# A change to a kernel

A Trainium2 kernel in Tile for eight cores. Each change is traced through the code before it is run; then its result is given, and at the end why.

## The inputs

From the reference program:

~~~python
D_MODEL = 1024
BATCH = 1
SEQ = 2048
DEPTH = 1
MIX_WIDTH = D_MODEL
FOURIER_WIDTH = MIX_WIDTH // 2
FOURIER_GROUPS = 8
FOURIER_GROUP_DIM = FOURIER_WIDTH // FOURIER_GROUPS
HYENA_WIDTH = MIX_WIDTH - FOURIER_WIDTH
HYENA_ORDER = 2
SHORT_CONV = 3
POS_BANDS = 16
POS_EMB_DIM = 1 + 2 * POS_BANDS
FILTER_HIDDEN = 64
FILTER_INNER_LAYERS = 2
N_DIRECTIONS = 2
IN_WIDTH = FOURIER_WIDTH + (HYENA_ORDER + 1) * HYENA_WIDTH
D_FF = 4 * D_MODEL
DECAY_TARGET = 1e-2
FAST_DECAY_PCT = 0.3
SLOW_DECAY_PCT = 1.5
MAX_DECAY = math.log(DECAY_TARGET) / FAST_DECAY_PCT
MIN_DECAY = math.log(DECAY_TARGET) / SLOW_DECAY_PCT
EPS = 1e-5
kernel_name = 'hybrid_fnet_hyena_parallel_block'
_drawn_inputs = setup_float32
def setup_float32(seed: int = 0) -> dict:
    key = jax.random.key(0)
    ks = jax.random.split(key, 20)
    f32 = jnp.float32
    def nrm(k, shape, scale):
        return jax.random.normal(k, shape, f32) * scale
    def gain(k, shape):
        return 1.0 + 0.02 * jax.random.normal(k, shape, f32)
    return {
        'x': jax.random.normal(ks[0], (BATCH, SEQ, D_MODEL), f32),
        'g_mix': gain(ks[1], (DEPTH, D_MODEL)),
        'w_in': nrm(ks[2], (DEPTH, D_MODEL, IN_WIDTH), D_MODEL ** -0.5),
        'conv_w': nrm(ks[3], (DEPTH, SHORT_CONV, (HYENA_ORDER + 1) * HYENA_WIDTH), SHORT_CONV ** -0.5),
        'conv_b': nrm(ks[4], (DEPTH, (HYENA_ORDER + 1) * HYENA_WIDTH), 0.01),
        'filt_w0': nrm(ks[5], (DEPTH, POS_EMB_DIM, FILTER_HIDDEN), POS_EMB_DIM ** -0.5),
        'filt_b0': nrm(ks[6], (DEPTH, FILTER_HIDDEN), 0.1),
        'filt_w_inner': nrm(ks[7], (DEPTH, FILTER_INNER_LAYERS, FILTER_HIDDEN, FILTER_HIDDEN), FILTER_HIDDEN ** -0.5),
        'filt_b_inner': nrm(ks[8], (DEPTH, FILTER_INNER_LAYERS, FILTER_HIDDEN), 0.1),
        'filt_freq': gain(ks[9], (DEPTH, FILTER_HIDDEN)),
        'filt_w_out': nrm(ks[10], (DEPTH, FILTER_HIDDEN, HYENA_ORDER * N_DIRECTIONS * HYENA_WIDTH), FILTER_HIDDEN ** -0.5),
        'long_d': nrm(ks[11], (DEPTH, HYENA_ORDER, HYENA_WIDTH), 0.1),
        'g_fourier': gain(ks[12], (DEPTH, FOURIER_WIDTH)),
        'g_hyena': gain(ks[13], (DEPTH, HYENA_WIDTH)),
        'w_out': nrm(ks[14], (DEPTH, MIX_WIDTH, D_MODEL), MIX_WIDTH ** -0.5),
        'g_mlp': gain(ks[15], (DEPTH, D_MODEL)),
        'w_fc1': nrm(ks[16], (DEPTH, D_MODEL, D_FF), D_MODEL ** -0.5),
        'w_fc2': nrm(ks[17], (DEPTH, D_FF, D_MODEL), D_FF ** -0.5),
        'g_final': gain(ks[18], (D_MODEL,)),
    }
def setup_float32(seed=0):
    import zlib
    import numpy as np
    out = dict(_drawn_inputs(seed))
    spreads = {}
    factors = {'g_fourier': 5.386, 'g_hyena': 5.459, 'g_mlp': 3.789, 'g_final': 2.909}
    for name, (base, spread) in spreads.items():
        noise = np.random.default_rng([zlib.crc32(name.encode()), seed]).standard_normal(out[name].shape)
        drawn = base * np.exp(spread * noise) if base else spread * noise
        out[name] = __import__('jax').numpy.asarray(drawn.astype(out[name].dtype))
    for name, factor in factors.items():
        out[name] = (out[name] * factor).astype(out[name].dtype)
    return out
def setup_inputs():
    return {k: jnp.asarray(v).astype(jnp.bfloat16) for k, v in setup_float32(0).items()}
~~~

## The kernel

This version passes the check below.

~~~python
import math
import numpy as np
import concourse.bass as bass
from concourse import mybir
BF = mybir.dt.bfloat16
F16 = mybir.dt.float16
F32 = mybir.dt.float32
ACTF = mybir.ActivationFunctionType
ALU = mybir.AluOpType
GROUPS = [list(range(8))]
CORES = ("core_a", "core_b", "hbm")
MAGIC = 12582912.0
EPS = 1e-5
WARM = 9
def input_shard_spec():
    return {
        "x": (None, CORES, None),
        "long_d": (None, None, CORES),
    }
def _block8(m):
    out = np.zeros((16, 8, 16, 8), np.float64)
    for c in range(8):
        out[:, c, :, c] = m
    return out.reshape(128, 128)
def _tables():
    n1 = np.arange(128)
    n2 = np.arange(16)
    k1 = np.arange(128)
    kk = k1 + 0.5
    ri = lambda z: np.concatenate([z.real, z.imag], axis=1)
    E = np.exp(-2j * np.pi * np.outer(n1, kk) / 256)
    Er = -np.exp(-2j * np.pi * np.outer(255 - n1, kk) / 256)
    tw = np.repeat(np.exp(-2j * np.pi * np.outer(n2, kk) / 4096), 8, axis=0)
    f16 = np.exp(-2j * np.pi * np.outer(n2, n2) / 16)
    C, S = _block8(f16.real), _block8(-f16.imag)
    G = 2.0**-5
    E2 = np.exp(-2j * np.pi * np.outer(n1, k1) / 128)
    tw2 = np.repeat(np.exp(-2j * np.pi * np.outer(n2, k1) / 2048), 8, axis=0)
    def two(a, b, za=None, zb=None):
        a, b = a.copy(), b.copy().reshape(128, 16, 8)[:, :, ::-1].reshape(128, 128)
        rows = np.arange(128) % 8 == 0
        if za:
            a[rows] = 0
        if zb:
            b[rows] = 0
        return np.concatenate([a, b], axis=1)
    gen = [two(C, C), two(S, S), two(C, -C), two(-S, S)]
    spec = [two(C, C, zb=1), two(S, S, zb=1)]
    a, b = two(C, C, za=1), two(C, -C)
    rows = (np.arange(128) % 8 == 0)[:, None]
    cspr, cspi = two(-S, S).copy(), two(C, -C).copy()
    lo = np.arange(256)[None, :] < 128
    cspr = np.where(rows, np.where(lo, 0.0, two(C, C)), cspr)
    cspi = np.where(rows, np.where(lo, 0.0, two(S, S)), cspi)
    spec += [cspi, cspr]
    cols = [ri(E), ri(Er), tw.real, tw.imag, C, S, -S,
            np.concatenate([C, S], 1) * G, np.concatenate([-S, C], 1) * G,
            ri(E2), tw2.real, tw2.imag, *gen, *spec]
    names = ["E", "Er", "twr", "twi", "C", "S", "mS", "Ya", "Yb", "E2", "t2r", "t2i",
             "g0", "g1", "g2", "g3", "s0", "s1", "s2", "s3"]
    offs, o = {}, 0
    for n, c in zip(names, cols):
        offs[n] = (o, c.shape[1])
        o += c.shape[1]
    cA = np.concatenate(cols, axis=1).astype(np.float16)
    en = []
    for s in range(16):
        z = np.exp(2j * np.pi * np.outer(kk, 16 * n1 + s) / 4096) * 2.0**-6
        en += [z.real, -z.imag]
    eN = np.concatenate(en, axis=1).astype(np.float16)
    m = np.arange(64)
    D = np.zeros((64, 64))
    for s in range(64):
        D[:, s] = np.cos(2 * np.pi * m * s / 64) if s <= 32 else np.sin(2 * np.pi * m * (s - 32) / 64)
    D /= math.sqrt(2048 * 64)
    l = 2048
    pos = np.arange(l, dtype=np.float32)
    t = pos / np.float32(l - 1)
    bands = np.linspace(1e-4, 15, 16, dtype=np.float32)
    ang = (np.float32(2.0 * np.pi) * pos / np.float32(l))[:, None] * bands[None, :]
    z = np.concatenate([t[:, None], np.cos(ang), -np.sin(ang)], axis=-1)
    zt = np.zeros((128, 8, 128), np.float32)
    zz = z.reshape(128, 16, 33)
    for h in range(2):
        zt[64 * h:64 * h + 33] = zz[:, 8 * h:8 * h + 8, :].transpose(2, 1, 0)
    zt = zt.reshape(128, 1024).astype(np.float16)
    dmin, dmax = math.log(1e-2) / 1.5, math.log(1e-2) / 0.3
    delta = np.abs(np.linspace(dmin, dmax, 512)).reshape(8, 64)
    jf = 16 * n1[:, None] + n2[None, :]
    jb = np.where(n2[None, :] == 0, 16 * (n1[:, None] + 1), 16 * n1[:, None] + 16 - n2[None, :])
    dec = np.stack([np.exp(-(j / 2047.0)[None, :, :, None] * delta[:, None, None, :]) for j in (jf, jb)], axis=2)
    dec = dec.reshape(8, 128, 2, 16, 8, 8).transpose(0, 1, 2, 4, 3, 5).reshape(8, 128, 2 * 1024).astype(np.float16)
    oc = np.arange(128)
    sel = (oc[:, None] % 8 == oc[None, :] % 8).astype(np.float32)
    f32s = sel
    return cA, offs, eN, D.astype(np.float32), zt, dec, f32s
def _ap(base, off, dims):
    return bass.AP(base.tensor, base.offset + off, [list(base.ap[0])] + [list(d) for d in dims])
def kernel(tc, ins, outs):
    import ml_dtypes
    nc = tc.nc
    V, A, G, T, SY = nc.vector, nc.scalar, nc.gpsimd, nc.tensor, nc.sync
    out = outs[0]
    cA_np, offs, eN_np, D_np, zt_np, dec_np, sel_np = _tables()
    idn_np = np.zeros((128, 320), np.float32)
    idn_np[:, :128] = np.eye(128)
    idn_np[:64, 128:192] = D_np
    idn_np[:, 192:320] = sel_np
    idn_np = idn_np.astype(ml_dtypes.bfloat16)
    NA = cA_np.shape[1]
    NA1 = offs["Ya"][0]
    d_cA = nc.inline_tensor(cA_np, name="c_a")
    d_eN = nc.inline_tensor(eN_np, name="c_en")
    d_id = nc.inline_tensor(idn_np, name="c_id")
    d_zt = nc.inline_tensor(zt_np, name="c_zt")
    d_dec = nc.inline_tensor(dec_np, name="c_dec")
    with tc.sbuf_pool(name="pers", bufs=1) as PP, tc.psum_pool(name="ps", bufs=4) as PS:
        def bank(name, tag, dt=F32, n=512):
            return PS.tile([128, n], dt, name=name, tag={"c":"a"}.get(tag, tag), bufs={"a": 3, "b": 5, "c": 3}[tag])
        x = PP.tile([128, 2, 1024], BF, name="x")
        yT = PP.tile([128, 8, 2, 128], BF, name="yT")
        xT = PP.tile([128, 8, 2, 128], BF, name="xT", tag="hT")
        ident = PP.tile([128, 320], BF, name="ident")
        gv = PP.tile([128, 3, 8], BF, name="gv")
        gvf = PP.tile([128, 3, 8], F32, name="gvf")
        st = PP.tile([128, 40], F32, name="st")
        wout = PP.tile([128, 8, 1024], BF, name="wout", tag="w16")
        x1 = PP.tile([128, 2, 1024], F32, name="x1")
        big = lambda n: PP.tile([128, 8192], BF, name=n, tag="w1", bufs=4)
        mhalf = PP.tile([128, 16], F32, name="mhalf")
        gate = PP.tile([1, 64], BF, name="gate")
        G.memset(mhalf[:], -0.5)
        epst = PP.tile([128, 1], F32, name="epst")
        G.memset(epst[:], EPS)
        A.activation(st[:, 39:40], mhalf[:, 0:1], ACTF.Sin)
        def rstd(dst, src, n):
            G.tensor_scalar(out=dst, in0=src, scalar1=1.0 / n, scalar2=EPS, op0=ALU.mult, op1=ALU.add)
            G.tensor_tensor(out=dst, in0=dst, in1=mhalf[:, 0:dst.shape[-1]], op=ALU.pow)
        def rstd_act(dst, src, n):
            A.activation(dst, src, ACTF.Sqrt, scale=1.0 / n, bias=epst[:, 0:1])
            V.reciprocal(out=dst, in_=dst)
        FPC = tc.sbuf_pool(name="front", bufs=1)
        FP = FPC.__enter__()
        cA = FP.tile([128, NA], F16, name="cA")
        eN = FP.tile([128, 32, 128], F16, name="eN")
        ct = lambda n: cA[:, offs[n][0]:offs[n][0] + offs[n][1]]
        winA, winB = big("winA"), big("winB")
        e1 = big("e1")
        Hk = [e1[:, 0:2048], e1[:, 2048:4096]]
        dec = e1[:, 4096:6144].bitcast(F16)
        zt = e1[:, 6144:7168].bitcast(F16)
        e2 = big("e2")
        srcs = [e2[:, 0:2048], e2[:, 2048:4096]]
        fu = e2[:, 4096:6144].bitcast(F32)
        fr = e2[:, 6144:8192].bitcast(F32)
        W0 = FP.tile([128, 3, 128], BF, name="W0")
        fb = FP.tile([128, 4], BF, name="fb")
        fbf = FP.tile([128, 8], F32, name="fbf")
        wos = FP.tile([64, 4, 64], BF, name="wos")
        wo = FP.tile([128, 2, 2, 2, 64], BF, name="wo")
        ldv = FP.tile([8, 16], BF, name="ldv")
        ldf = FP.tile([128, 16], F32, name="ldf")
        cwr = FP.tile([128, 256], BF, name="cwr")
        cwf = FP.tile([128, 8], F32, name="cwf")
        brow = FP.tile([128, 256], BF, name="brow")
        ones = FP.tile([128, 128], BF, name="ones")
        f32s = FP.tile([128, 128], F32, name="f32s")
        RT = FP.tile([128, 2, 3, 128], BF, name="RT")
        H = FP.tile([128, 8, 130], F16, name="H")
        H0 = FP.tile([128, 128], F16, name="H0")
        Pt = [FP.tile([128, 2052], BF, name=f"Pt{i}") for i in range(2)]
        wi = ins["w_in"][0]
        xs = FP.tile([128, 2, 1024], BF, name="xs", tag="sq", bufs=2)
        dg = FP.tile([128, 2, 128], F16, name="dg")
        G.memset(W0[:], 0.0)
        SY.dma_start(out=x[:], in_=ins["x"][0].rearrange("(p two) d -> p two d", two=2))
        SY.dma_start(out=W0[0:33, 0, 0:64], in_=ins["filt_w0"][0])
        SY.dma_start(out=zt, in_=d_zt[:, :])
        SY.dma_start(out=W0[0:64, 1:3, 0:64], in_=ins["filt_w_inner"][0].rearrange("j a b -> a j b"))
        SY.dma_start(out=fb[0:64, 0:1], in_=ins["filt_b0"][0].unsqueeze(1))
        SY.dma_start(out=fb[0:64, 1:3], in_=ins["filt_b_inner"][0].rearrange("j a -> a j"))
        SY.dma_start(out=fb[0:64, 3:4], in_=ins["filt_freq"][0].unsqueeze(1))
        SY.dma_start(out=ident[:], in_=d_id[:, :])
        SY.dma_start(out=gv[:, 0], in_=ins["g_mix"][0].rearrange("(k p) -> p k", p=128))
        def load_win(win, col):
            for t, c in col:
                for q in range(4):
                    SY.dma_start(out=win[:].rearrange("p (k t c) -> p k t c", k=8, t=2)[:, 2 * q:2 * q + 2, t],
                                 in_=wi[q * 256:(q + 1) * 256, c:c + 512].rearrange("(k p) c -> p k c", p=128))
        load_win(winA, ((1, 1536), (0, 512)))
        SY.dma_start(out=cA[:, 0:NA1], in_=d_cA[:, 0:NA1])
        load_win(winB, ((0, 0), (1, 1024)))
        SY.dma_start(out=cA[:, NA1:NA], in_=d_cA[:, NA1:NA])
        SY.dma_start(out=gv[:, 1], in_=ins["g_mlp"][0].rearrange("(k p) -> p k", p=128))
        SY.dma_start(out=gv[:, 2, 0:4], in_=ins["g_fourier"][0].rearrange("(k p) -> p k", p=128))
        SY.dma_start(out=gv[:, 2, 4:8], in_=ins["g_hyena"][0].rearrange("(k p) -> p k", p=128))
        pid = G.partition_id()
        G.memset(wo[:], 0.0)
        G.memset(brow[:], 0.0)
        G.memset(cwr[:], 0.0)
        own = bass.ds(pid * 64, 64)
        G.dma_start(out=wos[:], in_=ins["filt_w_out"][0].rearrange("a (e c) -> a e c", c=512)[:, :, own])
        cws = ins["conv_w"][0].rearrange("j (t c) -> j t c", t=3)
        cbs = ins["conv_b"].rearrange("o (t c) -> o t c", t=3)
        def rest_pool():
            G.dma_start(out=dec, in_=d_dec[bass.ds(pid, 1)].rearrange("o p f -> (o p) f"))
            G.dma_start(out=cwr[0:3, 0:128].rearrange("j (t c) -> j t c", t=2), in_=cws[:, 0::2, own])
            G.dma_start(out=cwr[0:3, 192:256], in_=cws[:, 1, own])
            G.dma_start(out=brow[0:1, 0:128].rearrange("j (t c) -> j t c", t=2), in_=cbs[:, 0::2, own])
            G.dma_start(out=brow[0:1, 192:256], in_=cbs[:, 1, own])
            G.dma_start(out=ldv[:], in_=ins["long_d"][0].rearrange("o (g c) -> c (o g)", c=8))
            G.memset(ones[:], 1.0)
            G.memset(ldf[:], 0.0)
            G.memset(RT[:, 1], 0.0)
            G.memset(H[:, :, 128:130], 0.0)
            G.memset(H0[:], 0.0)
            for i in range(2):
                G.memset(Pt[i][:, 0:2], 0.0)
                G.memset(Pt[i][:, 2050:2052], 0.0)
        def exchange(dst, src, pat):
            with tc.collective(replica_groups=GROUPS, shared_outs=[dst], sems=1) as cc:
                (recv,) = cc.sems
                inc = cc.remote_dma_broadcast_einops(dst, src, remote_sem=recv, rearrange=pat)
                cc.wait_inc(recv, inc, acquire=[dst])
        def send(i):
            dstP = Pt[i][:, 2:2050].rearrange("p (r f) -> p r f", r=8)
            exchange(dstP, srcs[i].rearrange("p (s f) -> p s f", s=8), "R p S f -> S p R f")
        def mm_in(i, t, j, k, out_):
            c0 = k * 1024 + t * 512 + j * 128
            T.matmul(out_, lhsT=(winA, winB)[i][:, c0:c0 + 128], rhs=xT[:, k].rearrange("p b q -> p (b q)"), start=(k == 0), stop=(k == 7))
        def evac_in(i, t, j, pi, n):
            sv = srcs[i].rearrange("p (s q b) -> p s q b", s=8, b=2)
            for u in range(2):
                s0 = 2 * j + u
                dst = sv[64 * t:64 * t + 64, s0:s0 + 2 * n - 1:2].rearrange("p s q b -> p s b q")
                ps_ = pi[64 * u:64 * u + 64, 0:256 * n].rearrange("p (s b q) -> p s b q", s=n, b=2)
                if u:
                    A.activation(dst, ps_, ACTF.Copy)
                else:
                    V.tensor_copy(dst, ps_)
        def load_after(src, loads):
            first = SY.dma_start(out=gate[0:1, 0:src.shape[-1]], in_=src)
            with tc.issue_after(first.ins):
                loads()
        w1 = []
        def load_w1(q0, q1):
            for q in range(q0, q1):
                w1.append(big(f"w1_{q}"))
                for h in range(2):
                    SY.dma_start(out=w1[q][:, h * 4096:(h + 1) * 4096].rearrange("p (k f) -> p k f", k=4),
                                 in_=ins["w_fc1"][0, h * 512:(h + 1) * 512, q * 1024:(q + 1) * 1024].rearrange("(k p) f -> p k f", p=128))
        H2 = [FP.tile([128, 1024], F16, name=f"H2{j}", tag="h2", bufs=2) for j in range(2)]
        pmt = {}
        def f_mm(j, hh):
            cur = zt if j == 0 else H2[j - 1]
            pmt[hh] = bank("pm", "a")
            T.matmul(pmt[hh][:], lhsT=W0[:, j], rhs=cur[:, hh * 512:(hh + 1) * 512], start=True, stop=True)
        def f_u(j, hh):
            A.activation(fu[:, hh * 512:(hh + 1) * 512], pmt[hh][:], ACTF.Identity, scale=fbf[:, 4:5], bias=fbf[:, 5 + j:6 + j])
        def f_red(hh):
            u = fu[:, hh * 512:(hh + 1) * 512]
            r1 = fr[:, hh * 512:(hh + 1) * 512]
            V.tensor_scalar(out=r1, in0=u, scalar1=MAGIC, scalar2=None, op0=ALU.add)
            V.scalar_tensor_tensor(out=r1, in0=r1, scalar=MAGIC, in1=u, op0=ALU.subtract, op1=ALU.subtract)
        def f_sin(j, hh):
            r1 = fr[:, hh * 512:(hh + 1) * 512]
            if j < 2:
                A.activation(H2[j][:, hh * 512:(hh + 1) * 512], r1, ACTF.Sin, scale=-6.283185)
            else:
                A.activation(H[:, hh * 4:hh * 4 + 4, 0:128], r1.rearrange("p (a b) -> p a b", a=4), ACTF.Sin, scale=-6.283185)
        xtp = {}
        def x_mm(k2):
            pt = xtp[k2] = bank("xtp", "a")
            for k in range(2):
                for b in range(2):
                    c0 = (k2 * 2 + k) * 128
                    T.matmul(pt[:, (k * 2 + b) * 128:(k * 2 + b + 1) * 128], lhsT=x[:, b, c0:c0 + 128], rhs=dg[:, b], start=True, stop=True)
        def x_ev(kk):
            src = xtp[kk // 2][:, (kk % 2) * 256:(kk % 2) * 256 + 256]
            dst = xT[:, kk].rearrange("p b q -> p (b q)")
            if kk % 2:
                A.activation(dst, src, ACTF.Copy, scale=gvf[:, 0, kk:kk + 1])
            else:
                V.tensor_scalar(out=dst, in0=src, scalar1=gvf[:, 0, kk:kk + 1], scalar2=None, op0=ALU.mult)
        wov = [[wo[:, h, d].rearrange("p o c -> p (o c)") for d in range(2)] for h in range(2)]
        pht = {}
        def h_mm(d, qt):
            ph = pht[d, qt] = bank("ph", "b")
            for q in range(4):
                n2 = qt * 4 + q
                o_ = ph[:, q * 128:(q + 1) * 128]
                if d == 0:
                    T.matmul(o_, lhsT=H[:, n2 % 8, 0:128], rhs=wov[n2 // 8][0], start=True, stop=(n2 > 0))
                    if n2 == 0:
                        T.matmul(o_, lhsT=H0[:], rhs=wov[0][1], start=False, stop=True)
                elif n2 == 0:
                    T.matmul(o_, lhsT=H[:, 0, 1:129], rhs=wov[0][1], start=True, stop=True)
                else:
                    m2 = 16 - n2
                    T.matmul(o_, lhsT=H[:, m2 % 8, 0:128], rhs=wov[m2 // 8][1], start=True, stop=True)
        def h_ev(d, qt):
            ph = pht[d, qt]
            if d:
                hx = FP.tile([128, 512], BF, name="hx", tag="hx", bufs=2)
                A.activation(hx[:], ph[:], ACTF.Copy)
                ph = hx
            for o in range(2):
                V.tensor_tensor(out=_ap(Hk[d], o * 1024 + qt * 32, [[128, 8], [8, 4], [1, 8]]),
                                in0=_ap(ph[:], o * 64, [[8, 8], [128, 4], [1, 8]]),
                                in1=_ap(dec, d * 1024 + qt * 32, [[128, 8], [8, 4], [1, 8]]), op=ALU.mult)
        E_ = mybir.EngineType
        with tc.manual_schedule(engines={E_.PE, E_.DVE, E_.Activation, E_.Pool}):
            wz = FP.tile([128, 512], BF, name="wz", tag="hx", bufs=2)
            V.memset(wz[:], 0.0)
            pwz = bank("pwz", "b")
            for _ in range(WARM):
                T.matmul(pwz[:], lhsT=wz[:, 0:128], rhs=wz[:], start=True, stop=True)
            A.activation(xs[:, 0], x[:, 0], ACTF.Square, accum_out=st[:, 0:1])
            V.scalar_tensor_tensor(out=xs[:, 1], in0=x[:, 1], scalar=1.0, in1=x[:, 1], op0=ALU.mult, op1=ALU.mult, accum_out=st[:, 1:2])
            rstd(st[:, 2:4], st[:, 0:2], 1024)
            rest_pool()
            V.tensor_copy(W0[64:128, 0, 64:128], W0[0:64, 0, 0:64])
            V.tensor_copy(W0[64:128, 1:3, 64:128], W0[0:64, 1:3, 0:64])
            V.tensor_copy(fbf[0:64, 0:4], fb[0:64])
            V.tensor_copy(fbf[64:128, 0:4], fb[0:64])
            V.tensor_scalar(out=fbf[:, 4:5], in0=fbf[:, 3:4], scalar1=1.0 / (2 * math.pi), scalar2=None, op0=ALU.mult)
            for j in range(3):
                V.tensor_mul(fbf[:, 5 + j:6 + j], fbf[:, j:j + 1], fbf[:, 4:5])
            f_mm(0, 0)
            f_mm(0, 1)
            f_u(0, 0)
            f_u(0, 1)
            for b in range(2):
                V.tensor_scalar(out=dg[:, b], in0=ident[:, 0:128], scalar1=st[:, 2 + b:3 + b], scalar2=None, op0=ALU.mult)
            V.tensor_copy(gvf[:, 0], gv[:, 0])
            x_mm(0)
            f_red(0)
            f_sin(0, 0)
            x_mm(1)
            x_ev(0)
            x_ev(1)
            f_red(1)
            f_sin(0, 1)
            x_mm(2)
            x_ev(2)
            x_ev(3)
            x_mm(3)
            x_ev(4)
            x_ev(5)
            f_mm(1, 0)
            x_ev(6)
            x_ev(7)
            f_mm(1, 1)
            f_u(1, 0)
            f_u(1, 1)
            f_red(0)
            f_sin(1, 0)
            f_red(1)
            f_sin(1, 1)
            pv = [bank("pv", "b") for _ in range(4)]
            for k in range(8):
                for j in range(4):
                    mm_in(0, 1, j, k, pv[j][:, 0:256])
                if k == 3:
                    f_mm(2, 0)
                    f_mm(2, 1)
                    f_u(2, 0)
                    f_u(2, 1)
                    f_red(0)
                    f_sin(2, 0)
                    f_red(1)
                    f_sin(2, 1)
            for h in range(2):
                V.tensor_copy(wo[64 * h:64 * h + 64, h].rearrange("p d o c -> p o d c"), wos[:].rearrange("p (o d) c -> p o d c", o=2))
            V.tensor_copy(H0[:, 0:1], H[:, 0, 0:1])
            V.tensor_copy(f32s[:], ident[:, 192:320])
            for j in range(4):
                evac_in(0, 1, j, pv[j], 1)
            for q in range(4):
                if q % 2 == 0:
                    pi = bank("pi", "a")
                for k in range(8):
                    mm_in(0, 0, q, k, pi[:, (q % 2) * 256:(q % 2) * 256 + 256])
                h_mm(0, q)
                h_ev(0, q)
                if q % 2:
                    evac_in(0, 0, q - 1, pi, 2)
            send(0)
            for q in range(4):
                h_mm(1, q)
                h_ev(1, q)
            pcw = bank("pcw", "c")
            for i in range(2):
                T.matmul(pcw[:, i * 4:i * 4 + 4], lhsT=cwr[:, i * 128:(i + 1) * 128], rhs=ident[:, 0:4], start=True, stop=True)
            V.tensor_copy(cwf[:], pcw[:, 0:8])
            V.tensor_copy(RT[0:64, 1, 1, 0:64], ident[0:64, 128:192])
            for j in range(3):
                V.tensor_scalar(out=RT[:, 0, j], in0=ident[:, 0:128], scalar1=cwf[:, j:j + 1], scalar2=None, op0=ALU.mult)
                V.tensor_scalar(out=RT[64:128, 1, j, 64:128], in0=ident[64:128, 64:128], scalar1=cwf[64:128, 4 + j:5 + j], scalar2=None, op0=ALU.mult)
            V.tensor_copy(ldf[0:8, :], ldv[:])
        def load_mid():
            SY.dma_start(out=eN[:].rearrange("p a b -> p (a b)"), in_=d_eN[:, :])
        load_after(Pt[0][0:1, 2:66], load_mid)
        def load_mid2():
            for k in range(2):
                SY.dma_start(out=wout[:, k * 4:k * 4 + 4], in_=ins["w_out"][0, k * 512:(k + 1) * 512].rearrange("(k p) d -> p k d", p=128))
            load_w1(0, 2)
        def inproj1():
            for t in range(2):
                for j in range(4):
                    if j % 2 == 0:
                        pi = bank("pi", "a")
                    for k in range(8):
                        mm_in(1, t, j, k, pi[:, (j % 2) * 256:(j % 2) * 256 + 256])
                    if j % 2:
                        evac_in(1, t, j - 1, pi, 2)
                        yield
            send(1)
            load_after(Pt[1][0:1, 2:66], load_mid2)
            yield
        s16 = FP.tile([128, 2, 16], F32, name="s16")
        ssb = FP.tile([128, 16], F32, name="ssb")
        done = set()
        def sumsq():
            pss = bank("pss", "c")
            sqs = []
            for d in range(2):
                sq = FP.tile([128, 2048], BF, name=f"sq{d}", tag="sq", bufs=2)
                for h in range(2):
                    A.activation(sq[:, h * 1024:(h + 1) * 1024], Hk[d][:, h * 1024:(h + 1) * 1024], ACTF.Square)
                sqs.append(sq)
            yield
            for i in range(16):
                for d in range(2):
                    T.matmul(pss[:, i:i + 1], lhsT=sqs[d][:, i * 128:(i + 1) * 128], rhs=ones[:, 0:1], start=(d == 0), stop=(d == 1))
            V.tensor_copy(ssb[:], pss[:, 0:16])
            psd = bank("psd", "c")
            T.matmul(psd[:, 0:16], lhsT=f32s[:], rhs=ssb[:], start=True, stop=True)
            T.matmul(psd[:, 16:32], lhsT=f32s[:], rhs=ldf[:], start=True, stop=True)
            V.tensor_copy(s16[:, 1], psd[:, 16:32])
            A.activation(s16[:, 0], psd[:, 0:16], ACTF.Sqrt, bias=epst[:, 0:1])
            V.reciprocal(out=s16[:, 0], in_=s16[:, 0])
            done.add("s16")
            yield
        flat = lambda t: t[:].rearrange("p a b c -> p (a b c)")
        def sb(name, tag, bufs=5):
            return FP.tile([128, 2, 2, 128], BF, name=name, tag=tag, bufs=bufs)
        def twiddle(pu, tr, ti, W):
            ub = sb("ub", "t0")
            A.activation(flat(ub), pu[:], ACTF.Copy)
            yield
            ta, tb = sb("ta", "a0"), sb("tb", "b0")
            g4 = lambda t: t[:].rearrange("p a b c -> p (a b) c")
            V.tensor_tensor(out=g4(ta), in0=g4(ub), in1=_ap(tr, 0, [[0, 4], [1, 128]]), op=ALU.mult)
            V.tensor_tensor(out=g4(tb), in0=g4(ub), in1=_ap(ti, 0, [[0, 4], [1, 128]]), op=ALU.mult)
            P = sb("P", "p0")
            W.tensor_tensor(out=P[:, :, 0], in0=ta[:, :, 0], in1=tb[:, :, 1], op=ALU.subtract)
            W.tensor_tensor(out=P[:, :, 1], in0=ta[:, :, 1], in1=tb[:, :, 0], op=ALU.add)
            yield P
        def w2(P):
            px = bank("px", "b")
            T.matmul(px[:, 0:256], lhsT=ct("C"), rhs=P[:, :, 0], start=True, stop=False)
            T.matmul(px[:, 0:256], lhsT=ct("S"), rhs=P[:, :, 1], start=False, stop=True)
            T.matmul(px[:, 256:512], lhsT=ct("C"), rhs=P[:, :, 1], start=True, stop=False)
            T.matmul(px[:, 256:512], lhsT=ct("mS"), rhs=P[:, :, 0], start=False, stop=True)
            return px
        Kr = FP.tile([128, 2, 8, 128], BF, name="Kr")
        Ki = FP.tile([128, 2, 8, 128], BF, name="Ki")
        def spec(o, s):
            while o and ("Z", 0) not in done:
                yield
            pu = bank("pu", "b")
            for g in range(2):
                cg = s * 2 + g
                for d, e in ((0, "E"), (1, "Er")):
                    T.matmul(pu[:, g * 256:(g + 1) * 256], lhsT=Hk[d][:, (o * 8 + cg) * 128:(o * 8 + cg + 1) * 128],
                             rhs=ct(e), start=(d == 0), stop=(d == 1))
            yield
            for P in twiddle(pu, ct("twr"), ct("twi"), V if o == 0 else G):
                yield
            px = w2(P)
            while "s16" not in done:
                yield
            for g in range(2):
                cg = s * 2 + g
                i = o * 8 + cg
                A.activation(Kr[:, o, cg], px[:, g * 128:(g + 1) * 128], ACTF.Identity,
                             scale=s16[:, 0, i:i + 1], bias=s16[:, 1, i:i + 1])
                A.activation(Ki[:, o, cg], px[:, 256 + g * 128:256 + (g + 1) * 128], ACTF.Copy, scale=s16[:, 0, i:i + 1])
            done.add(("K", o, s))
            yield
        Z = [FP.tile([128, 2, 8, 16, 8], BF, name=f"Z{i}") for i in range(2)]
        def tstage(i):
            for qt in range(4):
                pz = bank("pz", "c")
                for q in range(4):
                    n2 = qt * 4 + q
                    o_ = pz[:, q * 128:(q + 1) * 128]
                    taps = [_ap(Pt[i][:], 2 + n2 + j - 1, [[16, 128]]) for j in range(3)]
                    c0 = 64 * i
                    if i:
                        T.matmul(o_[:, 0:64], lhsT=taps[1], rhs=RT[:, 1, 1, 0:64], start=True, stop=True)
                    T.matmul(o_[:, c0:128], lhsT=ones[:], rhs=brow[:, i * 128 + c0:(i + 1) * 128], start=True, stop=False)
                    for j in range(3):
                        T.matmul(o_[:, c0:128], lhsT=taps[j], rhs=RT[:, i, j, c0:128], start=False, stop=(j == 2))
                dst = _ap(Z[i][:], qt * 32, [[128, 16], [8, 4], [1, 8]])
                src = _ap(pz[:], 0, [[8, 16], [128, 4], [1, 8]])
                if i and qt % 2:
                    A.activation(dst, src, ACTF.Copy)
                else:
                    V.tensor_copy(dst, src)
                if qt == 3:
                    done.add(("Z", i))
                yield
        Yf = FP.tile([128, 16, 64], BF, name="Yf")
        R2 = [PP.tile([128, 8, 128], BF, name=f"R{i}") for i in range(2)]
        Pf = FP.tile([128, 8, 2, 128], BF, name="Pf", tag="sq", bufs=2)
        def fourier():
            while ("Z", 1) not in done:
                yield
            for s in range(4):
                pu = bank("puf", "b")
                for g in range(2):
                    T.matmul(pu[:, g * 256:(g + 1) * 256], lhsT=Z[1][:, 0, s * 2 + g].rearrange("p n c -> p (n c)"),
                             rhs=ct("E2"), start=True, stop=True)
                yield
                ub = sb("ubf", "t0")
                A.activation(flat(ub), pu[:], ACTF.Copy)
                yield
                ta, tb = sb("taf", "a0"), sb("tbf", "b0")
                g4 = lambda t: t[:].rearrange("p a b c -> p (a b) c")
                V.tensor_tensor(out=g4(ta), in0=g4(ub), in1=_ap(ct("t2r"), 0, [[0, 4], [1, 128]]), op=ALU.mult)
                V.tensor_tensor(out=g4(tb), in0=g4(ub), in1=_ap(ct("t2i"), 0, [[0, 4], [1, 128]]), op=ALU.mult)
                G.tensor_tensor(out=Pf[:, 2 * s:2 * s + 2, 0], in0=ta[:, :, 0], in1=tb[:, :, 1], op=ALU.subtract)
                G.tensor_tensor(out=Pf[:, 2 * s:2 * s + 2, 1], in0=ta[:, :, 1], in1=tb[:, :, 0], op=ALU.add)
                yield
            for g in range(4):
                pf = bank("pf", "c")
                pre = "s" if g == 0 else "g"
                seq = [(0, 0, 0), (0, 1, 1), (1, 1, 2), (1, 0, 3)]
                for n, (c, r, w) in enumerate(seq):
                    T.matmul(pf[:, 0:256], lhsT=Pf[:, c * 4 + g, r], rhs=ct(pre + str(w)), start=(n == 0), stop=(n == 3))
                yield
                v3 = pf[:, 0:256].rearrange("p (h k m) -> p h k m", h=2, k=16)
                V.tensor_copy(Yf[:, :, 8 * g:8 * g + 8], v3[:, 0])
                if g:
                    A.activation(Yf[:, :, 57 - 8 * g:65 - 8 * g], v3[:, 1], ACTF.Copy)
                else:
                    A.activation(Yf[:, :, 57:64], v3[:, 1, :, 0:7], ACTF.Copy)
                    A.activation(Yf[:, :, 32:33], v3[:, 1, :, 7:8], ACTF.Copy)
            done.add("yf")
            yield
        Yh = FP.tile([128, 16, 64], BF, name="Yh")
        z1 = FP.tile([128, 8, 16, 8], BF, name="z1")
        Qs = {}
        def conv(o, s):
            zs = Z[0][:, 1] if o == 0 else z1[:]
            ch = s // 2
            while ("Z", 0) not in done or (o and ("z1", ch) not in done):
                yield
            pu = bank("puz", "b")
            for g in range(2):
                T.matmul(pu[:, g * 256:(g + 1) * 256], lhsT=zs[:, s * 2 + g].rearrange("p n c -> p (n c)"),
                         rhs=ct("E"), start=True, stop=True)
            yield
            for P in twiddle(pu, ct("twr"), ct("twi"), V):
                yield
            px = w2(P)
            yield
            xb = sb("xb", "t0")
            A.activation(flat(xb), px[:], ACTF.Copy)
            yield
            while ("K", o, s) not in done:
                yield
            tc_, td = sb("tc", "a0"), sb("td", "b0")
            for t_, K in ((tc_, Kr), (td, Ki)):
                V.tensor_tensor(out=t_[:].rearrange("p r a b -> p r (a b)"), in0=xb[:].rearrange("p r a b -> p r (a b)"),
                                in1=_ap(K[:, o, s * 2:s * 2 + 2], 0, [[0, 2], [1, 256]]), op=ALU.mult)
            Y = sb("Y", "p0")
            V.tensor_tensor(out=Y[:, 0], in0=tc_[:, 0], in1=td[:, 1], op=ALU.subtract)
            V.tensor_tensor(out=Y[:, 1], in0=tc_[:, 1], in1=td[:, 0], op=ALU.add)
            yield
            pq = bank("pq", "b")
            for g in range(2):
                T.matmul(pq[:, g * 256:(g + 1) * 256], lhsT=Y[:, 0, g], rhs=ct("Ya"), start=True, stop=False)
                T.matmul(pq[:, g * 256:(g + 1) * 256], lhsT=Y[:, 1, g], rhs=ct("Yb"), start=False, stop=True)
            yield
            if s % 2 == 0:
                Qs[o, ch] = FP.tile([128, 32, 32], BF, name="Q", tag="q0", bufs=2)
            Q = Qs[o, ch]
            A.activation(Q[:].rearrange("p n (g c) -> p g n c", g=4)[:, s % 2 * 2:s % 2 * 2 + 2],
                         pq[:].rearrange("p (g n c) -> p g n c", g=2, n=32), ACTF.Copy)
            yield
            if s % 2 == 0:
                return
            pw = bank("pw", "b")
            for n2 in range(16):
                for r in range(2):
                    T.matmul(pw[:, n2 * 32:(n2 + 1) * 32], lhsT=eN[:, n2 * 2 + r], rhs=Q[:, r * 16 + n2], start=(r == 0), stop=(r == 1))
            yield
            pwv = pw[:].rearrange("p (n g c) -> p g n c", n=16, g=4)
            while o and ("Z", 1) not in done:
                yield
            gt = Z[0][:, 0] if o == 0 else Z[1][:, 1]
            dst = z1[:, ch * 4:ch * 4 + 4] if o == 0 else Yh[:, :, ch * 32:ch * 32 + 32].rearrange("p n (g c) -> p g n c", g=4)
            V.tensor_tensor(out=dst, in0=pwv, in1=gt[:, ch * 4:ch * 4 + 4], op=ALU.mult)
            done.add(("z1", ch) if o == 0 else ("yh", ch))
            yield
        def run(lanes):
            lanes = [(list(j), w, []) for j, w in lanes]
            while any(j or a for j, _, a in lanes):
                for jobs, width, act in lanes:
                    while jobs and len(act) < width:
                        act.append(jobs.pop(0))
                    for g in list(act):
                        if next(g, "end") == "end":
                            act.remove(g)
        tc.keep_in_program_order(V.tensor_copy(gvf[:, 1:3], gv[:, 1:3]))
        def branch(i):
            c = 4 + 2 * i
            sc = FP.tile([128, 2, 8, 64], BF, name="sc", tag="sc", bufs=2)
            rv = R2[i][:].rearrange("p r (l c) -> p l r c", l=2)
            sj = FP.tile([128, 2, 8, 64], BF, name="sj", tag="sj", bufs=1)
            if i:
                V.tensor_copy(sc[:], rv)
            for l in range(2):
                A.activation(sj[:, l], rv[:, l], ACTF.Square, accum_out=st[:, c + l:c + l + 1])
            rstd_act(st[:, c:c + 2], st[:, c:c + 2], 512)
            if i == 0:
                for l in range(2):
                    V.tensor_scalar(out=sc[:, l], in0=rv[:, l], scalar1=st[:, c + l:c + l + 1], scalar2=None, op0=ALU.mult)
            pt = bank("ytp", "c", BF, 1024)
            for kt in range(4):
                for l in range(2):
                    T.transpose(pt[:, (kt * 2 + l) * 128:(kt * 2 + l + 1) * 128],
                                sc[:, l, 2 * kt:2 * kt + 2].rearrange("p r c -> p (r c)"), ident[:, 0:128])
            yield
            for kt in range(4):
                src = pt[:, kt * 256:(kt + 1) * 256]
                dst = yT[:, i * 4 + kt]
                if i == 0:
                    dst = dst.rearrange("p b (k q) -> p k q b", k=2)
                    src = src.rearrange("p (k q b) -> p k q b", k=2, b=2)
                else:
                    dst = dst.rearrange("p b q -> p (b q)")
                g = gvf[:, 2, i * 4 + kt:i * 4 + kt + 1]
                if kt % 2:
                    A.activation(dst, src, ACTF.Copy, scale=g)
                else:
                    V.tensor_scalar(out=dst, in0=src, scalar1=g, scalar2=None, op0=ALU.mult)
            yield
            if i == 0:
                for b in range(2):
                    for h in range(2):
                        po = bank("pof", "c")
                        for k in range(4):
                            T.matmul(po[:], lhsT=yT[:, k, b], rhs=wout[:, k, h * 512:(h + 1) * 512], start=(k == 0), stop=(k == 3))
                        V.tensor_tensor(out=x1[:, b, h * 512:(h + 1) * 512], in0=po[:], in1=x[:, b, h * 512:(h + 1) * 512], op=ALU.add)
                        yield
        def fourier_out():
            while "yf" not in done:
                yield
            exchange(R2[0][:], Yf[:].rearrange("p (s k) c -> p s (k c)", s=8), "R p S f -> S p R f")
            load_after(R2[0][0:1, 0, 0:64], lambda: load_w1(2, 4))
            yield
            yield from branch(0)
        run([([spec(0, s) for s in range(4)] + [conv(o, s) for o in range(2) for s in range(4)], 4),
             ([tstage(0), inproj1(), tstage(1)], 1),
             ([sumsq()] + [spec(1, s) for s in range(4)], 1),
             ([fourier(), fourier_out()], 1)])
        exchange(R2[1][:], Yh[:].rearrange("p (b l) c -> p b (l c)", b=8), "R (S a) b f -> S (a b) R f")
        for _ in branch(1):
            pass
        FPC.__exit__(None, None, None)
        with tc.sbuf_pool(name="back", bufs=1, reuse_waits="tile") as BP:
            gfin = BP.tile([128, 1024], BF, name="gfin")
            w2t = [BP.tile([128, 8, 1024], BF, name=f"w2_{q}") for q in range(4)]
            def load_w2():
                for q in range(4):
                    for h in range(2):
                        SY.dma_start(out=w2t[q][:, h * 4:h * 4 + 4],
                                     in_=ins["w_fc2"][0, q * 1024 + h * 512:q * 1024 + (h + 1) * 512, :].rearrange("(k p) d -> p k d", p=128))
                SY.dma_start(out=gfin[:], in_=ins["g_final"][:].unsqueeze(0).to_broadcast([128, 1024]))
            load_after(R2[1][0:1, 0, 0:64], load_w2)
            hT = PP.tile([128, 8, 2, 128], BF, name="hmT", tag="hT")
            x1b = BP.tile([128, 2, 1024], BF, name="x1b")
            pos = []
            for b in range(2):
                pt = bank("htp", "b", BF, 1024)
                for h in range(2):
                    hs = slice(h * 512, (h + 1) * 512)
                    po = bank("po", "ab"[h])
                    for k in range(4, 8):
                        T.matmul(po[:], lhsT=yT[:, k, b], rhs=wout[:, k, hs], start=(k == 4), stop=(k == 7))
                    V.scalar_tensor_tensor(out=x1b[:, b, hs], in0=po[:], scalar=st[:, 6 + b:7 + b],
                                           in1=x1[:, b, hs], op0=ALU.mult, op1=ALU.add)
                    pos.append((po, b, hs))
                    for k in range(h * 4, h * 4 + 4):
                        T.transpose(pt[:, k * 128:(k + 1) * 128], x1b[:, b, k * 128:(k + 1) * 128], ident[:, 0:128])
                    for k in range(h * 4, h * 4 + 4):
                        src = pt[:, k * 128:(k + 1) * 128]
                        if k % 2:
                            A.activation(hT[:, k, b], src, ACTF.Copy, scale=gvf[:, 1, k:k + 1])
                        else:
                            V.tensor_scalar(out=hT[:, k, b], in0=src, scalar1=gvf[:, 1, k:k + 1], scalar2=None, op0=ALU.mult)
            for po, b, hs in pos:
                V.scalar_tensor_tensor(out=x1[:, b, hs], in0=po[:], scalar=st[:, 6 + b:7 + b],
                                       in1=x1[:, b, hs], op0=ALU.mult, op1=ALU.add)
            for b in range(2):
                sj = BP.tile([128, 1024], BF, name="sjb", tag="sjb", bufs=1)
                A.activation(sj[:], x1[:, b], ACTF.Square, accum_out=st[:, 8 + b:9 + b])
            V.tensor_scalar(out=st[:, 8:10], in0=st[:, 8:10], scalar1=1.0 / 1024, scalar2=EPS, op0=ALU.mult, op1=ALU.add)
            V.reciprocal(out=st[:, 8:10], in_=st[:, 8:10])
            aT = PP.tile([128, 32, 256], BF, name="aT", tag="w16")
            for f2 in range(16):
                pm = bank("pm1", "ab"[f2 % 2])
                for f in range(2):
                    fb_ = f2 * 2 + f
                    for k in range(8):
                        c0 = k * 1024 + (fb_ % 8) * 128
                        T.matmul(pm[:, f * 256:(f + 1) * 256], lhsT=w1[fb_ // 8][:, c0:c0 + 128],
                                 rhs=hT[:, k].rearrange("p b q -> p (b q)"), start=(k == 0), stop=(k == 7))
                rl = BP.tile([128, 512], BF, name="rl", bufs=3)
                A.activation(rl[:], pm[:], ACTF.Relu)
                V.scalar_tensor_tensor(out=aT[:, f2 * 2:f2 * 2 + 2].rearrange("p a b -> p (a b)"), in0=pm[:], scalar=0.0, in1=rl[:], op0=ALU.max, op1=ALU.mult)
            for b in range(2):
                ob = BP.tile([128, 1024], BF, name="ob", bufs=2)
                sj = BP.tile([128, 1024], BF, name="sjb", tag="sjb", bufs=1)
                for h in range(2):
                    hs = slice(h * 512, (h + 1) * 512)
                    pm = bank("pm2", "ab"[h])
                    for f in range(32):
                        T.matmul(pm[:], lhsT=aT[:, f, b * 128:(b + 1) * 128],
                                 rhs=w2t[f // 8][:, f % 8, hs], start=(f == 0), stop=(f == 31))
                    V.scalar_tensor_tensor(out=x1[:, b, hs], in0=pm[:], scalar=st[:, 8 + b:9 + b], in1=x1[:, b, hs], op0=ALU.mult, op1=ALU.add)
                    A.activation(sj[:, hs], x1[:, b, hs], ACTF.Square, accum_out=st[:, 12 + 2 * b + h:13 + 2 * b + h])
                V.tensor_tensor(out=st[:, 16 + b:17 + b], in0=st[:, 12 + 2 * b:13 + 2 * b], in1=st[:, 13 + 2 * b:14 + 2 * b], op=ALU.add)
                rstd_act(st[:, 16 + b:17 + b], st[:, 16 + b:17 + b], 1024)
                V.scalar_tensor_tensor(out=ob[:], in0=x1[:, b], scalar=st[:, 16 + b:17 + b], in1=gfin[:], op0=ALU.mult, op1=ALU.mult)
                ga = big(f"ga{b}")
                gav = ga[:].rearrange("p (r f) -> p r f", r=8)
                with tc.collective(replica_groups=GROUPS, shared_outs=[gav], sems=1) as cc:
                    (recv,) = cc.sems
                    inc = cc.remote_dma_broadcast_einops(gav, ob[:], remote_sem=recv, repeat="R p f -> S p R f")
                    cc.wait_inc(recv, inc, acquire=[gav])
                SY.dma_start(out=out[0].rearrange("(r p two) d -> p two r d", r=8, two=2)[:, b], in_=gav)
~~~

## The check

Each version is built for the chip and then run in the instruction-level simulator with its race detector on. The run must end, and the outputs must be finite and agree with the reference within bounds. A version can fail by a data race, a semaphore race, a deadlock, NaN or inf, wrong values, a read of memory that it has not written, or a refusal by the build. The simulator fills memory that was never written with NaN and refuses most reads of bytes that still belong to an earlier tile. Tile gives a tile its slot at its first write; tiles of one tag take their slots in the order in which the code first writes them, while other ready work may be reordered; a deadlock over slots is found when the kernel is built. The race detector takes semaphore waits and drains, with what follows from them, as order. Queue order serves between TensorE's matmuls and transposes, except in the row-tile case below; on another engine it does not order a compute instruction's write after an earlier compute instruction's read, whatever the distance. It also counts as data races, when nothing orders them, two engines on one PSUM bank and 32-partition quadrant, reads included; two matmuls from different row tiles of one tiling mode into one bank and quadrant; and two Pool instructions in which different Q7 cores both read or both write the same 16 partitions, the cores being counted from each operand's start partition. A wait on an engine's compute instruction covers its earlier compute instructions. Most reads of SBUF or PSUM bytes last written under another tensor's name are refused, padding included.

## Change 1, to the kernel above

~~~diff
--- before.py
+++ after.py
@@ -610,12 +610,14 @@
             lanes = [(list(j), w, []) for j, w in lanes]
             while any(j or a for j, _, a in lanes):
                 for jobs, width, act in lanes:
-                    while jobs and len(act) < width:
+                    if jobs and len(act) < width:
                         act.append(jobs.pop(0))
                     for g in list(act):
                         if next(g, "end") == "end":
                             act.remove(g)
-        tc.keep_in_program_order(V.tensor_copy(gvf[:, 1:3], gv[:, 1:3]))
+        def step(g, n=1):
+            for _ in range(n):
+                next(g, None)
         def branch(i):
             c = 4 + 2 * i
             sc = FP.tile([128, 2, 8, 64], BF, name="sc", tag="sc", bufs=2)
@@ -664,10 +666,22 @@
             load_after(R2[0][0:1, 0, 0:64], lambda: load_w1(2, 4))
             yield
             yield from branch(0)
-        run([([spec(0, s) for s in range(4)] + [conv(o, s) for o in range(2) for s in range(4)], 4),
-             ([tstage(0), inproj1(), tstage(1)], 1),
-             ([sumsq()] + [spec(1, s) for s in range(4)], 1),
-             ([fourier(), fourier_out()], 1)])
+        with tc.manual_schedule(engines={E_.PE}):
+            ip, sq_, t0 = inproj1(), sumsq(), tstage(0)
+            sp = [spec(0, s) for s in range(4)]
+            step(ip, 2)
+            step(sq_)
+            for g in sp:
+                step(g)
+            for _ in range(4):
+                step(t0)
+                for g in sp[:2]:
+                    step(g, 1) if _ < 2 else None
+            step(sq_)
+            run([(sp + [conv(o, s) for o in range(2) for s in range(4)], 4),
+                 ([ip, tstage(1)], 1),
+                 ([spec(1, s) for s in range(4)], 1),
+                 ([fourier(), fourier_out()], 1)])
         exchange(R2[1][:], Yh[:].rearrange("p (b l) c -> p b (l c)", b=8), "R (S a) b f -> S (a b) R f")
         for _ in branch(1):
             pass
~~~

### Trace

1. Hunks in order.
 - `run`: `while jobs and len(act) < width` becomes `if`, so one job joins a lane per round. No buffer is touched directly.
 - The line `tc.keep_in_program_order(V.tensor_copy(gvf[:, 1:3], gv[:, 1:3]))` goes, and a helper `step` stands in its place. This touches `gvf` rows 1 and 2 and `gv` rows 1 and 2.
 - The `run([...])` call moves under `tc.manual_schedule(engines={E_.PE})`, with hand steps of `inproj1`, `sumsq`, `spec(0, s)` and `tstage(0)` before it. This touches PSUM tags "a" (3 banks, shared with "c") and "b" (5 banks), and SBUF tags t0, a0, b0, p0, sq and q0.

2. `run` with `if`. Could a lane stop with jobs left? The outer condition is `any(j or a ...)`. Each round appends one job while `len(act) < width`, so the lists drain. Four-wide lane A fills one job at a time. The loop ends as long as every waited-for `done` key is set by some lane.

3. Hand steps. `inproj1` has four data yields, then one after `send(1)`.
 - `step(ip, 2)` emits t=0 with j=0,1 and j=2,3: two `pi` banks, both evacuated.
 - `step(sq_)` emits the Square activations. `pss` is only named there and is not yet written.
 - One step of each `sp` writes four `pu` banks in "b", leaving one of the five free.
 - Four steps of `t0` emit qt 0..3. At qt=3, `done.add(("Z", i))` precedes the yield, so ("Z",0) is set by the fourth step although the generator is not exhausted.
 - In trips 0 and 1, `sp[0]` and `sp[1]` each go through the ub copy and then ta, tb and P.
 - The second `step(sq_)` emits the `pss` and `psd` matmuls and sets "s16". The write order in tag "a" is pi, pi, pz ×4, pss, psd, each evacuated by a ScalarE or VectorE instruction that needs no later matmul. Nothing is lost by dropping `t0` and `sq_` afterwards.

4. Does a fixed PE order create a slot cycle? A cycle over the PSUM banks needs a bank whose evacuation depends on a matmul placed after the write of a tile five (or three) positions later. The candidate is `pw` of `conv(1, s)`, whose reader takes `Z[1]`. Rounds:
 - Lane B: R1 and R2 finish the in-projection, R3 is `send(1)`, R4 ends it, and R5 to R8 are `tstage(1)`, so ("Z",1) is set at R8.
 - Lane A: R1 gives K(0,0), R2 K(0,1), R5 K(0,2), R6 K(0,3). conv(0,0) writes `puz` at R5, conv(0,1) at R6, conv(0,2) at R7, conv(0,3) at R8. conv(0,1) writes `pw` at R14 and z1 half 0 at R15. conv(0,3) writes z1 half 1 at R17. conv(1,0) writes `puz` at R15, conv(1,1) at R16, and its `pw` comes at R24.
 - R24 is far after R8, so Z[1]'s matmuls precede that `pw` on PE. This cycle does not exist.

5. Could the other waits cross? Lane C sets K(1,0) at R4, K(1,1) at R9, K(1,2) at R14 and K(1,3) at R19. conv(1,0) reaches its K test at R20 and conv(1,3), which starts at R19, later still. The test never holds an `xb` slot. P and Y tiles live about one round each in staggered jobs, under the five bufs of p0. Lane D writes `puf` from R8, reaches the last Pf at R19 and "yf" at R24. `fourier_out` follows, with its exchange at R26. All lanes end, and no deadlock appears.

6. Does the reordering lose an input? `tstage(0)` now comes after half of `inproj1` on PE but still reads `Pt[0]`, filled by `send(0)` with `acquire=[dst]`. `tstage(1)` follows `send(1)` in program order (R3 before R5). `load_mid2` allocates w1_0 and w1_1 over winA and winB at R3, after the last `mm_in` at R2. w1_2 and w1_3 replace e1 and e2 at R26, after the last Hk read at R16 and the send of `srcs[1]` at R3. The sq slots go xs, sq0, sq1, Pf, and Pf is first written at R10, after the `pss` matmuls. These are in order.

7. PE neighbours. The manual order adds no new engine pair on a bank. Each PSUM tile still has writers and readers whose dependencies are tracked, and the matmul shapes are unchanged. Cross-bank traffic of A and V remains guarded by the same tile dependencies.

8. Removed copy. Who now writes `gvf[:, 1]` and `gvf[:, 2]`? The tile is `gvf = PP.tile([128, 3, 8], F32, name="gvf")`. Every mention of `gvf` as an output in the printed kernel:
 - `V.tensor_copy(gvf[:, 0], gv[:, 0])` inside the first manual block, 8 columns of row 0 only.
 - The deleted `V.tensor_copy(gvf[:, 1:3], gv[:, 1:3])`.
 There is no memset of `gvf`. The DMAs for g_mlp, g_fourier and g_hyena land in `gv`, a different bf16 tile, and do not reach `gvf`. The three hunks add no replacement. So 16 of 24 fp32 columns per partition are never written.

9. Who reads them? `branch(0)` has `g = gvf[:, 2, i * 4 + kt:i * 4 + kt + 1]`. At kt=0 this is column 16 of the flat tile, used as `scalar1=g` by V.tensor_scalar into `yT[:, 0]`. At kt=1 it is column 17, used as `scale=g` by the activation. kt=3 reads column 19, and `branch(1)` reads columns 20 to 23. The back part reads `gvf[:, 1, k:k + 1]`, columns 8 to 15, for hT. `gvf` sits in the persistent pool at bufs=1 under its own tag, so no earlier tile supplies leftover values. The memory is NaN-filled, and a consumed value would spread through yT and `pof` into x1 and the output.

10. Weighing. The hand-stepped schedule holds by the round count in step 4: Z[1] at R8 against `pw` at R24. The deleted copy fails on every schedule and every core. The first failing access is expected in `branch(0)`, at the scaling of the transposed Fourier half by `gvf[:, 2, 0:1]`, as a read of bytes never written. NaN in the output is the same fault seen later, so it ranks second. A deadlock at build from the PE ordering ranks last.

Verdict before the run: it reads memory that it has not written, or goes out of bounds (chance of passing: 2 in 100).

### Result

The version read memory that it had not written, or went out of bounds.

~~~text
concourse.bass_interp.WorkerFailure: Worker process crashed during simulation: 1 (exit code 1), 2 (exit code 1), 3 (exit code 1), 4 (exit code 1), 5 (exit code 1), 6 (exit code 1), 7 (exit code 1), 8 (exit code 1)
Worker 1 raised RuntimeError: Attempt to read data for sbuf tensor gvf_105 (id: 11) accessed memory that's uninitialized
(The other workers' errors are in this exception's `raised`, and on stderr.)
~~~

## Trying a fix

Steps 8 and 9 found this fault. The message, from Worker 1, names `gvf_105`, the `gvf` tile whose rows 1 and 2 lost their only writer with the deleted copy. That copy goes back at its place, ahead of every reader of those rows.

~~~diff
--- before.py
+++ after.py
@@ -616,4 +616,5 @@
                         if next(g, "end") == "end":
                             act.remove(g)
+        tc.keep_in_program_order(V.tensor_copy(gvf[:, 1:3], gv[:, 1:3]))
         def step(g, n=1):
             for _ in range(n):
~~~

The copy writes all 16 missing columns from `gv`, whose three DMAs come earlier, so `branch` and the back part read written gains. It takes no PSUM bank and no new tile. The failing version had already been built, so a slot deadlock is unlikely to return. What could still show is a race or a second unwritten read after the Fourier branch, hidden by the first stop; the fixed TensorE order gives neither an evident cause. Chance of passing: 91 in 100.

The patched version passed the check.

The patched version passed, so the missing copy was the one fault that the check saw, and the fixed TensorE order brought no deadlock or race in it. The patch cures the fault and takes back only the deletion of that copy. A plain `V.tensor_copy` there, without `tc.keep_in_program_order`, would write the same bytes; that form was not run. The patched version was not run on a chip.

## Why change 1 failed

The rule that decides the case comes from the check, which refuses a read of memory that the kernel has not written; a tile in its own slot starts out unwritten. Before the change, the copy ahead of `branch` protected these reads by carrying the late-loaded gains from `gv` to `gvf`.

On a chip, by the code, `yT` and `hT` would be scaled by whatever SBUF held at that place, so the output would be wrong (not run).

The trace in hindsight. Step 8 decided it, by listing the printed writers of `gvf` slice by slice; step 9 followed the reads. Step 8's count of three hunks is wrong: the printed diff has two, the first holding both the edit to `run` and the deletion. That count does not affect the finding.

The patched version keeps the hand steps, the PE order and the new `run`, and it passed. So the doubts weighed in steps 2 to 7, deadlock and lost tiles included, do not fail the check. The message names a tensor and no instruction, so step 10's choice of the first reader in `branch(0)` remains likely and is not confirmed.

To carry over. When a change removes or replaces a line that writes a tile, list all remaining writers of each slice of that tile and compare them with the slices read later. A load into a tile of a similar name, such as `gv` beside `gvf`, does not count.
